# Output projection: weight units recut by row chunks, output turns reordered, attention part accumulated in two halves over four PSUM banks

A Trainium2 kernel in raw Bass, reviewed for correctness before it was run.

## The reference

~~~python
import jax, jax.numpy as jnp
from jax import lax
import numpy as np
D_MODEL = 1024
BATCH = 1
SEQ = 512
DEPTH = 2
ATT_WIDTH = D_MODEL // 2
ATT_HEADS = 8
HEAD_DIM = ATT_WIDTH // ATT_HEADS
Q_BLOCK = 128
GMLP_WIDTH = D_MODEL // 4
GMLP_GROUPS = 4
GMLP_GROUP_DIM = GMLP_WIDTH // GMLP_GROUPS
CHUNK = 128
CONV_WIDTH = D_MODEL // 4
CONV_GROUPS = 4
CONV_K = 3
MIX_WIDTH = ATT_WIDTH + GMLP_WIDTH + CONV_WIDTH
SPLIT_SIZES = (ATT_WIDTH, ATT_WIDTH, ATT_WIDTH, ATT_HEADS,
               GMLP_WIDTH, GMLP_WIDTH,
               CONV_WIDTH, CONV_WIDTH, CONV_WIDTH)
IN_COLS = sum(SPLIT_SIZES)
PEER_HEADS = 8
N_KEYS = 128
N_EXPERTS = N_KEYS * N_KEYS
PEER_TOPK = 16
D_KEY = 256
D_HALF = D_KEY // 2
PEER_CHUNK = 128
EPS = 1e-6
kernel_name = "hybrid_fox_gmlp_conv_peer"
def rmsnorm(x, g):
    x32 = x.astype(jnp.float32)
    y = x32 * lax.rsqrt(jnp.mean(x32 * x32, axis=-1, keepdims=True) + EPS)
    return (y * g.astype(jnp.float32)).astype(x.dtype)
def forgetting_attention(q, k, v, cum_logf):
    Bn, S, H, dh = q.shape
    nq = S // Q_BLOCK
    scale = dh ** -0.5
    kh = k.transpose(0, 2, 1, 3)
    vh = v.transpose(0, 2, 1, 3)
    Fk = cum_logf.transpose(0, 2, 1)
    qb = q.reshape(Bn, nq, Q_BLOCK, H, dh).transpose(1, 0, 3, 2, 4)
    Fq = Fk.reshape(Bn, H, nq, Q_BLOCK).transpose(2, 0, 1, 3)
    key_pos = jnp.arange(S)
    def block(args):
        q_blk, fq_blk, i = args
        q_pos = i * Q_BLOCK + jnp.arange(Q_BLOCK)
        logits = jnp.einsum('bhqd,bhkd->bhqk', q_blk, kh).astype(jnp.float32) * scale
        logits = logits + fq_blk[..., :, None] - Fk[..., None, :]
        mask = key_pos[None, :] <= q_pos[:, None]
        logits = jnp.where(mask, logits, -1e30)
        p = jax.nn.softmax(logits, axis=-1).astype(vh.dtype)
        return jnp.einsum('bhqk,bhkd->bhqd', p, vh)
    out = lax.map(block, (qb, Fq, jnp.arange(nq)))
    return out.transpose(1, 0, 3, 2, 4).reshape(Bn, S, H * dh)
def chunked_gmlp(zu, zv, sgu_g, w_spatial, b_spatial):
    Bn, S, _ = zu.shape
    u = jax.nn.gelu(zu)
    v = jax.nn.gelu(zv).reshape(Bn, S, GMLP_GROUPS, GMLP_GROUP_DIM)
    v = rmsnorm(v, sgu_g.reshape(GMLP_GROUPS, GMLP_GROUP_DIM))
    v = v.reshape(Bn, S // CHUNK, CHUNK, GMLP_GROUPS, GMLP_GROUP_DIM)
    tril = jnp.tril(jnp.ones((CHUNK, CHUNK), dtype=bool))
    w = jnp.where(tril[None], w_spatial, jnp.zeros_like(w_spatial))
    mixed = jnp.einsum('gts,bcsgd->bctgd', w, v) + b_spatial.T[:, :, None]
    return u * mixed.reshape(Bn, S, GMLP_WIDTH)
def causal_shift(x, n):
    return jnp.pad(x, ((0, 0), (n, 0), (0, 0)))[:, :x.shape[1], :]
def short_gated_conv(h_in, gate_b, gate_c, conv_w):
    z = gate_c * h_in
    y = conv_w[0] * causal_shift(z, 2) + conv_w[1] * causal_shift(z, 1) + conv_w[2] * z
    return gate_b * y
def peer_ffn(h, w_query, sub_keys, expert_u, expert_v):
    Bn, S, D = h.shape
    T = Bn * S
    ht = h.reshape(T, D)
    q = (ht @ w_query).reshape(T, PEER_HEADS, D_KEY)
    s1 = jnp.einsum('thd,kd->thk', q[..., :D_HALF], sub_keys[0]).astype(jnp.float32)
    s2 = jnp.einsum('thd,kd->thk', q[..., D_HALF:], sub_keys[1]).astype(jnp.float32)
    v1, i1 = lax.top_k(s1, PEER_TOPK)
    v2, i2 = lax.top_k(s2, PEER_TOPK)
    cand = (v1[..., :, None] + v2[..., None, :]).reshape(T, PEER_HEADS, PEER_TOPK * PEER_TOPK)
    sc, ci = lax.top_k(cand, PEER_TOPK)
    e_idx = (jnp.take_along_axis(i1, ci // PEER_TOPK, axis=-1) * N_KEYS
             + jnp.take_along_axis(i2, ci % PEER_TOPK, axis=-1))
    gate = jax.nn.softmax(sc, axis=-1).astype(h.dtype)
    nc = T // PEER_CHUNK
    def chunk(args):
        xc, ec, gc = args
        a = jnp.einsum('chkd,cd->chk', expert_u[ec], xc)
        w = jax.nn.gelu(a) * gc
        return jnp.einsum('chk,chkd->cd', w, expert_v[ec])
    out = lax.map(chunk, (ht.reshape(nc, PEER_CHUNK, D),
                          e_idx.reshape(nc, PEER_CHUNK, PEER_HEADS, PEER_TOPK),
                          gate.reshape(nc, PEER_CHUNK, PEER_HEADS, PEER_TOPK)))
    return out.reshape(Bn, S, D)
def setup_inputs(seed: int = 0) -> dict:
    key = jax.random.key(seed)
    ks = jax.random.split(key, 16)
    f32 = jnp.float32
    nrm = lambda k, shp: jax.random.normal(k, shp, dtype=f32)
    return {
        "x": nrm(ks[0], (BATCH, SEQ, D_MODEL)),
        "norm1_g": 1.0 + 0.05 * nrm(ks[1], (DEPTH, D_MODEL)),
        "w_in": nrm(ks[2], (DEPTH, D_MODEL, IN_COLS)) * D_MODEL ** -0.5,
        "b_forget": 3.0 + 0.5 * nrm(ks[3], (DEPTH, ATT_HEADS)),
        "sgu_norm_g": 1.0 + 0.05 * nrm(ks[4], (DEPTH, GMLP_WIDTH)),
        "w_spatial": nrm(ks[5], (DEPTH, GMLP_GROUPS, CHUNK, CHUNK)) * CHUNK ** -0.5,
        "b_spatial": 1.0 + 0.1 * nrm(ks[6], (DEPTH, GMLP_GROUPS, CHUNK)),
        "conv_w": nrm(ks[7], (DEPTH, CONV_K, CONV_WIDTH)) * CONV_K ** -0.5,
        "mix_norm_g": 1.0 + 0.05 * nrm(ks[8], (DEPTH, MIX_WIDTH)),
        "w_out": nrm(ks[9], (DEPTH, MIX_WIDTH, D_MODEL)) * MIX_WIDTH ** -0.5,
        "norm2_g": 1.0 + 0.05 * nrm(ks[10], (DEPTH, D_MODEL)),
        "w_query": nrm(ks[11], (DEPTH, D_MODEL, PEER_HEADS * D_KEY)) * D_MODEL ** -0.5,
        "sub_keys": nrm(ks[12], (DEPTH, 2, N_KEYS, D_HALF)) * D_HALF ** -0.5,
        "expert_u": nrm(ks[13], (DEPTH, N_EXPERTS, D_MODEL)) * D_MODEL ** -0.5,
        "expert_v": nrm(ks[14], (DEPTH, N_EXPERTS, D_MODEL)) * PEER_HEADS ** -0.5,
        "final_g": 1.0 + 0.05 * nrm(ks[15], (D_MODEL,)),
    }
def reference(x, norm1_g, w_in, b_forget, sgu_norm_g, w_spatial, b_spatial, conv_w,
              mix_norm_g, w_out, norm2_g, w_query, sub_keys, expert_u, expert_v, final_g):
    Bn, S, _ = x.shape
    split_at = [int(s) for s in np.cumsum(SPLIT_SIZES)[:-1]]
    for l in range(DEPTH):
        h = rmsnorm(x, norm1_g[l])
        z = h @ w_in[l]
        zq, zk, zv, zf, gu, gv, c_in, c_b, c_c = jnp.split(z, split_at, axis=-1)
        logf = jax.nn.log_sigmoid((zf + b_forget[l]).astype(jnp.float32))
        cum_logf = jnp.cumsum(logf, axis=1)
        shp = (Bn, S, ATT_HEADS, HEAD_DIM)
        o_att = forgetting_attention(zq.reshape(shp), zk.reshape(shp), zv.reshape(shp), cum_logf)
        o_gmlp = chunked_gmlp(gu, gv, sgu_norm_g[l], w_spatial[l], b_spatial[l])
        o_conv = short_gated_conv(c_in, c_b, c_c, conv_w[l])
        g = mix_norm_g[l]
        mixed = jnp.concatenate([
            rmsnorm(o_att, g[:ATT_WIDTH]),
            rmsnorm(o_gmlp, g[ATT_WIDTH:ATT_WIDTH + GMLP_WIDTH]),
            rmsnorm(o_conv, g[ATT_WIDTH + GMLP_WIDTH:]),
        ], axis=-1)
        x = x + mixed @ w_out[l]
        h2 = rmsnorm(x, norm2_g[l])
        x = x + peer_ffn(h2, w_query[l], sub_keys[l], expert_u[l], expert_v[l])
    return rmsnorm(x, final_g)
_drawn_inputs = setup_inputs
def setup_inputs(seed=0):
    import zlib
    import numpy as np
    out = dict(_drawn_inputs(seed))
    spreads = {}
    factors = {}
    for name, (base, spread) in spreads.items():
        noise = np.random.default_rng([zlib.crc32(name.encode()), seed]).standard_normal(out[name].shape)
        drawn = base * np.exp(spread * noise) if base else spread * noise
        out[name] = __import__('jax').numpy.asarray(drawn.astype(out[name].dtype))
    for name, factor in factors.items():
        out[name] = (out[name] * factor).astype(out[name].dtype)
    return out
~~~

## The kernel before

This version passed the check below.

Parts that the change does not touch are left out, as marked.

~~~python
from contextlib import ExitStack
from itertools import accumulate
import concourse.bass as bass
from concourse import mybir
ALU = mybir.AluOpType
ACT = mybir.ActivationFunctionType
AX = mybir.AxisListType
F32 = mybir.dt.float32
BF16 = mybir.dt.bfloat16
U32 = mybir.dt.uint32
P = 128
HALF = P // 2
EPS = 1e-6
NEG = -3.0e38
MASKED = -1e30
COLS = 256
PAIR = 512
NBUF = 9
UNITBUF = 3
RING = 4
GROUP = 1
BODY = 9
ACT_LAG, DVE_LAG, POOL_LAG = 5, 5, 10
ADD_AT = 1
NORM_STEPS = 12
GAP = 10
LEAST = 400
UNIT_LOAD = 1500
P_STEP, PV_STEP, OUT_STEP, AT_STEP, ATT_TAIL = 2, 4, 5, 6, 7
def trunk_kernel(nc, x_d, norm1_g, w_in, b_forget, sgu_g, w_spatial, b_spatial, conv_w, mix_g, w_out,
                 norm2_g, w_query, sub_keys, uv, final_g, out_d):
    L = norm1_g.shape[0]
    T, D = x_d.shape
    TILES = T // P
    DC = D // P
    H = b_forget.shape[1]
    AW = D // 2
    DH = AW // H
    GW = sgu_g.shape[1]
    GG = w_spatial.shape[2]
    GD = GW // GG
    CW = conv_w.shape[3] * P
    CC = CW // P
    AC = AW // P
    GC = GW // P
    KEYS = sub_keys.shape[3]
    NE = uv.shape[0] // L
    PH = w_query.shape[3] // 2 // P
    UNITS = 2 * PH
    K = 16
    SLOTS = PH * K
    HC = 2
    CHUNKS = PH // HC
    CS = HC * K
    SCALE = float(DH) ** -0.5
    O_Q, O_K, O_V = 0, AW, 2 * AW
    O_F = 3 * AW
    O_G = O_F + H
    O_C = O_G + 2 * GW
    runs = [[0], [1], list(range(2, TILES))], [list(range(a, a + 2)) for a in range(0, TILES, 2)]
    passes = [(l, tiles) for l in range(L) for tiles in runs[min(l, 1)]]
    NP = len(passes)
    MT = max(len(tiles) for _, tiles in passes)
    first_seq = [sum(len(tiles) for _, tiles in passes[:p]) for p in range(NP + 1)]
    tile_of = [t for _, tiles in passes for t in tiles]
    pass_of = [p for p, (_, tiles) in enumerate(passes) for t in tiles]
    def opens_layer(p):
        return p == 0 or passes[p - 1][0] != passes[p][0]
    def closes_layer(p):
        return p == NP - 1 or passes[p + 1][0] != passes[p][0]
    IN = (("G", 0), ("G", 1), ("CC", 0), ("CI", 0), ("CB", 0), ("V", 0), ("V", 1),
          ("Q", 0), ("Q", 1), ("K", 0), ("K", 1))
    N_OUT = D // COLS
    NQ = UNITS * P // COLS
    units = [("G", 0, 0), ("G", 0, 1), ("CC", 0, None), ("CI", 0, None), ("CB", 0, None)]
    units += [(name, 0, half) for name in "VQK" for half in range(2)]
    units += [("O", f, half) for half in (1, 0) for f in range(0, N_OUT, 2)]
    units += [("QY", c, half) for c in range(0, NQ, 2) for half in range(2)]
    NU = len(units)
    HALVES = len([u for u in units if u[0] != "O" and u[2] == 0])
    def token_major(name):
        return name in ("G", "V")
    def together(name, f, nt):
        return [(name, i) for i in range(nt)] if token_major(name) else [(name, f), (name, f + 1)]
    def turns_in(nt):
        order = []
        for name, f in IN:
            if name in ("CC", "CI", "CB"):
                order.append((name, f))
            elif f == 0:
                order += together(name, f, nt)
        return order
    OUT_PARTS = {"OC": (2, AC + GC, DC), "OG": (1, AC, AC + GC), "OA": (0, 0, AC)}
    out_order = [(name, f) for f in range(N_OUT) for name in ("OC", "OG")] + [("OA", f) for f in range(N_OUT)]
    def turns(p):
        nt = len(passes[p][1])
        order = [("T1", i, f) for i in range(nt) for f in range(2)] + [("ZF",)] + turns_in(nt) + [("GM",), ("CS",), ("GT",)]
        for s in range(nt * H + ATT_TAIL):
            order += [("S", s)] if s < nt * H else []
            order += [("P", s - P_STEP)] if P_STEP <= s < nt * H + P_STEP else []
            order += [("AT", s // H - 1)] if s >= H and s % H == AT_STEP else []
        order += out_order
        order += [("T2", i, f) for i in range(nt) for f in range(2)]
        return order + [("QY", c) for c in range(NQ)]
    place, at = {}, 0
    for p in range(NP):
        for key in turns(p):
            place[p, key] = at
            at += 1
    def turn(p, *key):
        return place[p, key]
    def unit_steps(nt):
        return 5 if nt > 1 else 3
    def out_steps(nt, name):
        return nt + 1 if name == "OA" else 1
    def tail_steps(nt):
        return 2 * unit_steps(nt) + 2
    def scores_at(p):
        return 2 * unit_steps(len(passes[p][1])) - 2 if p else 1
    def take_at(p):
        return 2 * unit_steps(len(passes[p][1])) - 2 if p else 2
    def steps_to_queries(p):
        nt = len(passes[p][1])
        return (2 * NORM_STEPS + 4 * nt + nt + len(IN) * unit_steps(nt) + 4 + 3 * (nt * H + ATT_TAIL)
                + N_OUT * sum(out_steps(nt, name) for name in OUT_PARTS))
    def step_weights(p):
        nt, tiles = len(passes[p][1]), passes[p][1]
        unit = [(2 * nt * DC * P - UNIT_LOAD) // unit_steps(nt)] * unit_steps(nt)
        w = [LEAST] * NORM_STEPS + [4 * P] * (2 * nt) + [LEAST] * GAP + [DC * P] * nt
        for _ in IN:
            w += unit
        w += [nt * GW, LEAST, LEAST, nt * GW]
        for s in range(nt * H + ATT_TAIL):
            keys = [(tiles[v // H] + 1) * P if 0 <= v < nt * H else 0 for v in (s, s - P_STEP, s - PV_STEP)]
            w += [2 * keys[0] + P, keys[1], keys[2]]
        for name, f in out_order:
            n = out_steps(nt, name)
            _, lo, hi = OUT_PARTS[name]
            w += [(nt * (hi - lo) * COLS - UNIT_LOAD * (hi - lo) // DC) // n] * n
        w += [LEAST] * NORM_STEPS + [4 * P] * (2 * nt) + [LEAST] * GAP
        for _ in range(NQ):
# ... lines 142 to 145 left out
    def pass_steps(p):
        return len(weights_of[p])
    sums_of = [list(accumulate(w)) for w in weights_of]
    def slots_of(p):
        return len(passes[p][1]) * SLOTS
    def first_slot(p):
        return first_seq[p] * SLOTS
    NSLOTS = first_slot(NP)
    def pace(p):
        if p <= 2 and len(passes[1][1]) == 1:
            split = (first_slot(2) - 20) * sums_of[1][-1] // (sums_of[1][-1] + sums_of[2][-1])
            return (0, split) if p == 1 else (split, first_slot(2) - 20)
        return first_slot(p - 1), first_slot(p) - 20
    def steps_done(n):
        total = pass_steps(0)
        for p in range(1, NP):
            a, b = pace(p)
            total += sum(v * (b - a) <= sums_of[p][-1] * min(max(n + 1 - a, 0), b - a) for v in sums_of[p])
        return total + max(n + 1 - first_slot(NP - 1), 0)
    def due(n):
        return steps_done(n) if n >= 0 else pass_steps(0)
    def route_at(r):
        seq = r // CHUNKS
        if seq in first_seq and r % CHUNKS == 0:
            return CS * r - 18, 2
        p = pass_of[seq]
# ... lines 172 to 181 left out
    with ctx:
        def sb(name, shape, dt=F32):
            return ctx.enter_context(nc.sbuf_tensor(name, shape, dt))
        def sem(name):
            return ctx.enter_context(nc.semaphore(name))
        banks = [ctx.enter_context(nc.psum_tensor(f"bank{n}", [P, 512], F32)) for n in range(RING)]
        heads = [ctx.enter_context(nc.psum_tensor(f"heads{n}", [P, 512], F32)) for n in range(2)]
        acc = [ctx.enter_context(nc.psum_tensor(f"acc{n}", [P, 512], F32)) for n in range(2)]
# ... lines 190 to 280 left out
        s_mask = sem("spatial_mask_done")
        s_unit = [sem(f"unit{n}_loaded") for n in range(UNITBUF)]
        s_wf = sem("forget_weights_loaded")
        s_half = sem("first_rows_multiplied")
        s_scored = sem("scores_in_psum")
        s_taken = sem("scores_taken")
# ... lines 287 to 323 left out
        def wait_free(eng, p, *key):
            n = turn(p, *key)
            if n >= RING:
                eng.wait_ge(free[n % RING], n // RING)
            return banks[n % RING]
        def is_full(ins, p, *key):
            ins.then_inc(full[turn(p, *key) % RING], 1)
        def is_free(ins, p, *key):
            ins.then_inc(free[turn(p, *key) % RING], 1)
        def wait_freed(eng, p, *key):
            n = turn(p, *key)
            eng.wait_ge(free[n % RING], n // RING + 1)
        def unit_no(p, *key):
            return p * NU + units.index(key)
        def wait_unit_used(eng, p, name, f, half):
            if name != "O" and half == 0:
                before = [u for u in units[:units.index((name, f, half))] if u[0] != "O" and u[2] == 0]
                eng.wait_ge(s_half, HALVES * p + len(before) + 1)
                return
            if name == "O":
                key = ("OA" if half == 0 else "OG", f + 1)
            else:
                key = (name, f) if half is None else together(name, f, len(passes[p][1]))[-1]
            n = turn(p, *key)
            eng.wait_ge(full[n % RING], n // RING + 1)
        def wait_unit(eng, p, *key):
            n = unit_no(p, *key)
            eng.wait_ge(s_unit[n % UNITBUF], 16 * (n // UNITBUF + 1))
            if key[2] is None:
                return wring[n % UNITBUF][:].rearrange("p (c n) -> p c n", c=DC)
            return wring[n % UNITBUF][:].rearrange("p (c n) -> p c n", c=DC // 2)
        squares_before = [4 * first_seq[p] for p in range(NP + 1)]
        def idle(n):
            for _ in range(n):
                yield 1
        def part(done, total, steps):
            return done * steps // total > (done - 1) * steps // total
        def all_steps(dense, last_norms):
            for p in range(NP):
                yield from dense(p)
            yield from last_norms(NP - 1)
        def advance(work, n, count):
            for _ in range(n):
                if next(work, None) is None:
                    return
                count[0] += 1
        block = ctx.enter_context(nc.Block())
        @block.sync
        def _(sp):
            def load_unit(p, name, f, half):
                l, n = passes[p][0], unit_no(p, name, f, half)
                if n >= UNITBUF:
                    wait_unit_used(sp, (n - UNITBUF) // NU, *units[(n - UNITBUF) % NU])
                if name == "O":
                    w, o = w_out, 0
                elif name == "QY":
                    w, o = w_query, 0
                else:
                    w, o = w_in, {"G": O_G, "CC": O_C + 2 * CW, "CI": O_C, "CB": O_C + CW, "V": O_V, "Q": O_Q, "K": O_K}[name]
                width = COLS if half is None else PAIR
                rows = slice(0, DC) if half is None else slice(half * DC // 2, (half + 1) * DC // 2)
                sp.dma_start(wring[n % UNITBUF][:].rearrange("p (c n) -> p c n", n=width),
                             w[l, :, rows, o + f * COLS:o + f * COLS + width]).then_inc(s_unit[n % UNITBUF], 16)
            def load_forget(p):
                if p:
                    m = turn(p - 1, "ZF")
                    sp.wait_ge(full[m % RING], m // RING + 1)
                sp.dma_start(wf[:], w_in[passes[p][0], :, :, O_F:O_F + H]).then_inc(s_wf, 16)
            def load_layer(p):
                l = passes[p][0]
                if p:
                    m = turn(p - 1, "GM")
                    sp.wait_ge(full[m % RING], m // RING + 1)
                    sp.wait_ge(s_scored, NQ * p)
                    sp.wait_ge(s_vn, p)
                sp.dma_start(wsp[:], w_spatial[l]).then_inc(s_layer, 16)
                sp.dma_start(sgu_b[:], sgu_g[l:l + 1, :].broadcast_to([P, GW])).then_inc(s_layer, 16)
# ... lines 401 to 408 left out
            for t in passes[0][1]:
                load_x(t)
            sp.dma_start(g1[:], norm1_g.rearrange("l (c p) -> p l c", p=P), allow_slow_non_contiguous=True).then_inc(s_const, 16)
            for p in range(NP):
                load_forget(p)
                for k, key in enumerate(units):
                    load_unit(p, *key)
                    if p == 0 and k == 0:
                        sp.dma_start(bf[:], b_forget.rearrange("l h -> h l"), allow_slow_non_contiguous=True).then_inc(s_const, 16)
                        sp.dma_start(mixg[:], mix_g.rearrange("l p c -> p l c")).then_inc(s_const, 16)
                        sp.dma_start(bsp[:], b_spatial.rearrange("l p g -> p l g")).then_inc(s_const, 16)
                        sp.dma_start(cw[:], conv_w.rearrange("l p a c -> p l a c")).then_inc(s_const, 16)
                    if k == UNITBUF - 1 and opens_layer(p):
                        load_layer(p)
                    if key == ("K", 0, 1) and opens_layer(p):
                        load_gain(p)
                    if p == 0 and key == ("O", 0, 1):
                        for t in range(TILES):
                            if t not in passes[0][1]:
                                load_x(t)
            sp.wait_ge(s_h, first_seq[NP])
            sp.dma_start(gain[:], final_g.rearrange("(a d) -> a d", a=1).broadcast_to([P, D])).then_inc(s_gain, 16)
            for t in range(TILES):
                sp.wait_ge(s_out, t + 1)
                sp.dma_start(out_d[t * P:(t + 1) * P, :], fin[:, t % MT, :]).then_inc(s_st[t % MT], 16)
            for t in range(MT):
                sp.wait_ge(s_st[t], 16 * len(range(t, TILES, MT)))
        @block.gpsimd
        def _(pool):
            nc.gpsimd.memset(ident[:], 0.0).then_inc(s_setup, 1)
            nc.gpsimd.memset(causal[:], 0.0).then_inc(s_setup, 1)
            nc.gpsimd.memset(ones[:], 1.0).then_inc(s_setup, 1)
            nc.gpsimd.memset(neghalf[:], -0.5).then_inc(s_setup, 1)
            nc.gpsimd.iota(iota[:], pattern=[[1, K]], base=0, channel_multiplier=0,
                           allow_small_or_imprecise_dtypes=True).then_inc(s_setup, 1)
            pool.wait_ge(s_setup, 5)
            nc.gpsimd.affine_select(out=ident[:], in_=ident[:], compare_op=ALU.not_equal, fill=1.0, base=0,
# ... lines 446 to 450 left out
            for j in range(2):
                own = slice(j * HALF, (j + 1) * HALF)
                pool.wait_ge(s_setup, 8 + j)
                nc.gpsimd.tensor_copy(identc[own, :], ident[own, own]).then_inc(s_setup, 1)
# ... lines 455 to 460 left out
            def dense(p):
                l, tiles = passes[p]
                nt = len(tiles)
                yield from idle(3)
                inverse_roots(r1[:, 0:nt])
# ... lines 466 to 477 left out
                yield from idle(3)
                for f in range(N_OUT):
                    yield from idle(sum(out_steps(nt, name) for name in OUT_PARTS))
                yield from idle(3)
                inverse_roots(r2[:, 0:nt])
# ... lines 483 to 511 left out
        def _(act):
            steps = [0]
            def step(ins):
                steps[0] += 1
                ins.then_inc(s_act, 1)
                act.wait_ge(s_act, steps[0])
            def bank_view(b, shape):
                n = 1
# ... lines 520 to 526 left out
            squared = [0]
            def square(src, out, total):
                if squared[0]:
                    act.wait_ge(s_sq, squared[0])
                squared[0] += 1
                nc.scalar.activation(out[:, 0:src.shape[1]], src, ACT.Square, accum_out=total).then_inc(s_sq, 1)
            def gate_exp(seq, c):
                act.wait_ge(s_gexp, chunk_no(seq, c) + 1)
                nc.scalar.activation(top, top, ACT.Exp).then_inc(s_sc, 1)
            roots = [0]
            def dense(p):
                l, tiles = passes[p]
                nt, t0, q0 = len(tiles), tiles[0], first_seq[p]
                N = nt * P
# ... lines 541 to 582 left out
                for s in range(nt * H + ATT_TAIL):
                    if s < nt * H:
                        i, h = s // H, s % H
                        W = (tiles[i] + 1) * P
# ... lines 587 to 680 left out
        def _(dve):
            V = nc.vector
            steps = [0]
            def step(ins):
                steps[0] += 1
                ins.then_inc(s_vec, 1)
                dve.wait_ge(s_vec, steps[0])
            roots = [0]
            def mean_square(dst, src, width):
                return V.tensor_scalar(dst, src, 1.0 / width, EPS, ALU.mult, ALU.add)
            def ask_roots(ins):
# ... lines 692 to 710 left out
            def topk_head(seq, h, k):
# ... lines 712 to 732 left out
                step(V.max_index(n[:, 8:16], v[:, 8:16], s))
            def expert_numbers(l, seq, c, lo, hi):
                n, k = hi - lo, slice(lo * K, hi * K)
                places, sel, self = tidx[:, lo:hi, :].rearrange("p h k -> p (h k)"), tsel[:, k], tself[:, k]
# ... lines 737 to 758 left out
                step(V.tensor_scalar(epart[:, 0, k], epart[:, 0, k], float(l * NE), None, ALU.add))
                V.tensor_copy(eidx[:, seq % 2, c * CS + lo * K:c * CS + hi * K], epart[:, 0, k]).then_inc(s_idx, n)
                dve.wait_ge(s_idx, HC * chunk_no(seq, c) + hi)
            def dense(p):
                l, tiles = passes[p]
                nt, t0, q0 = len(tiles), tiles[0], first_seq[p]
                N = nt * P
                done = squares_before[p]
                yield from idle(3)
                dve.wait_ge(s_sq, done + nt)
                ask_roots(mean_square(r1[:, 0:nt], ss[:, 0:nt], D))
                yield from idle(NORM_STEPS - 3)
# ... lines 771 to 787 left out
                F = Frow[:, t0 * P:t0 * P + N]
                last = unit_steps(nt) - 1
                for name, f in IN:
                    for e in range(unit_steps(nt)):
# ... lines 792 to 829 left out
                        if name == "CB" and e < CC:
                            y = y_cv[:, e, 0:N]
                            wait_freed(dve, p, "CI", 0)
                            step(V.tensor_scalar(y, zpad[:, e, 0:N], cw[:, l, 0, e:e + 1], None, ALU.mult))
                            step(V.scalar_tensor_tensor(out=y, in0=zpad[:, e, 1:N + 1], scalar=cw[:, l, 1, e:e + 1], in1=y,
                                                        op0=ALU.mult, op1=ALU.add))
                            step(V.scalar_tensor_tensor(out=y, in0=zpad[:, e, 2:N + 2], scalar=cw[:, l, 2, e:e + 1], in1=y,
                                                        op0=ALU.mult, op1=ALU.add))
                            if e == 1 and not closes_layer(p):
                                step(V.tensor_copy(carry[:], zpad[:, :, N:N + 2]))
                        if (name, e) == ("CB", last):
# ... lines 841 to 844 left out
                            wait_freed(dve, p, "CB", 0)
                            V.tensor_tensor(mixC[:, :, 0:N], y, mixg[:, l, AC + GC:DC].unsqueeze(2).broadcast_to([P, CC, N]),
                                            ALU.mult).then_inc(s_cv, 1)
                        yield 1
                b = wait_full(dve, p, "GM")
                for g in range(GG):
                    sl = slice(g * GD, (g + 1) * GD)
                    u = ug[:, 0:nt, sl]
                    ins = V.scalar_tensor_tensor(out=u, in0=b[:, 0:nt * GW].rearrange("p (i n) -> p i n", i=nt)[:, :, sl],
# ... lines 854 to 861 left out
                b = wait_full(dve, p, "GT")
                is_free(V.tensor_tensor(hT[:, AC:AC + GC, 0:N], b[:, 0:GC * N].rearrange("p (c n) -> p c n", c=GC),
                                        mixg[:, l, AC:AC + GC].unsqueeze(2).broadcast_to([P, GC, N]), ALU.mult), p, "GT")
                yield 1
                for s in range(nt * H + ATT_TAIL):
                    if s < nt * H:
                        W, d = (tiles[s // H] + 1) * P, s % 2
                        b = wait_full(dve, p, "S", s)
                        if s >= 2:
                            wait_freed(dve, p, "S", s - 2)
                        V.tensor_reduce(nmax[:, d:d + 1], b[:, 0:W], AX.X, ALU.max, negate=True).then_inc(s_nmax, 1)
                    if s >= H and s % H == OUT_STEP:
                        i = s // H - 1
                        if i == 0:
                            dve.wait_ge(s_sq, done + 2 * nt)
                        wait_freed(dve, p, "S", i * H + H - 1)
                        step(V.reciprocal(rinv[:, i * H:(i + 1) * H], rsum[:, i * H:(i + 1) * H]))
# ... lines 879 to 883 left out
                    if s == nt * H + ATT_TAIL - 1:
                        dve.wait_ge(s_sq, done + 3 * nt)
                        wait_freed(dve, p, "CS")
                        step(V.memset(rm, 1.0))
                        step(mean_square(rm[:, 0:nt], ssm[:, 0:nt], AW))
                        step(mean_square(rm[:, 2:2 + nt], ssm[:, 2:2 + nt], GW))
                        ask_roots(mean_square(rm[:, 4:4 + nt], ssm[:, 4:4 + nt], CW))
                    yield from (1, 1)
                    if s >= H and s % H == AT_STEP:
                        i = s // H - 1
                        b = wait_full(dve, p, "AT", i)
                        is_free(V.tensor_tensor(hT[:, 0:AC, i * P:(i + 1) * P], b[:].rearrange("p (c n) -> p c n", c=AC),
                                                mixg[:, l, 0:AC].unsqueeze(2).broadcast_to([P, AC, P]), ALU.mult),
                                p, "AT", i)
                    yield 1
                dve.wait_ge(s_rms, roots[0])
                for name, f in out_order:
                    cols, k = slice(f * COLS, (f + 1) * COLS), OUT_PARTS[name][0]
                    yield from idle(out_steps(nt, name) - 1)
                    b = wait_full(dve, p, name, f)
                    if name != "OC":
                        wait_freed(dve, p, "OC" if name == "OG" else "OG", f)
                    for i, t in enumerate(tiles):
                        xs = x[:, t, cols]
                        ins = V.scalar_tensor_tensor(out=xs, in0=b[:, i * COLS:(i + 1) * COLS],
                                                     scalar=rm[:, 2 * k + i:2 * k + i + 1], in1=xs,
                                                     op0=ALU.mult, op1=ALU.add)
                    is_free(ins, p, name, f)
                    if (name, f) == out_order[-1]:
                        wait_freed(dve, p, name, f)
                        dve.nop().then_inc(s_x, nt)
                    yield 1
                yield from idle(3)
                dve.wait_ge(s_sq, done + 4 * nt)
                ask_roots(mean_square(r2[:, 0:nt], ss2[:, 0:nt], D))
                yield from idle(3)
# ... lines 920 to 931 left out
            def add_experts(seq, t):
                dve.wait_ge(s_used, (seq + 1) * SLOTS)
                low, high = slice(0, HALF), slice(HALF, P)
                first, second = slice(0, D // 2), slice(D // 2, D)
                V.tensor_tensor(x[low, t, first], acc[0][low, :], x[low, t, first], ALU.add)
                V.tensor_tensor(x[high, t, second], acc[1][low, :], x[high, t, second], ALU.add)
# ... lines 938 to 959 left out
            for n in range(NSLOTS):
                seq, j = n // SLOTS, n % SLOTS
                for r in routes(n):
                    if n == route_at(r)[0]:
                        plan[r] = routing(passes[0][0] + r // CHUNKS // TILES, r // CHUNKS, r % CHUNKS)
                    for _ in range(route_at(r)[1]):
                        next(plan[r], None)
                advance(work, due(n - DVE_LAG) - count[0], count)
                dve.wait_ge(s_land[n % NBUF], 16 * (n // NBUF + 1))
                uu = arena[:, n % NBUF, 0:D]
                V.tensor_tensor_reduce(out=uu, in0=uu, in1=h_nat[:, seq % 3, :], scale=1.0, scalar=0.0,
                                       op0=ALU.mult, op1=ALU.add,
                                       accum_out=dots[:, n % BODY:n % BODY + 1]).then_inc(s_dot, 1)
                if j == ADD_AT and seq:
                    add_experts(seq - 1, tile_of[seq - 1])
            assert all(next(r, None) is None for r in plan.values())
# ... lines 976 to 980 left out
        def _(pe):
            def mm(out, lhsT, rhs, start, stop):
                return nc.tensor.matmul(out, lhsT, rhs, start=start, stop=stop)
            def dense(p):
                l, tiles = passes[p]
                nt, t0, q0 = len(tiles), tiles[0], first_seq[p]
                N = nt * P
                UN = nt * H
# ... lines 989 to 1010 left out
                def product(name):
                    w = wait_unit(pe, p, name, 0, None)
                    b = wait_free(pe, p, name, 0)
                    done, total = 0, 2 * DC
# ... lines 1015 to 1022 left out
                def pair(name, f):
                    keys = together(name, f, nt)
                    bs = [wait_free(pe, p, *key) for key in keys]
                    groups = 1 if token_major(name) else 2
                    order = [(half, k) for half in range(2) for k in range(len(keys))]
# ... lines 1028 to 1031 left out
                    for half, k in order:
                        w, b = wait_unit(pe, p, name, f, half), bs[k]
                        for j in range(groups):
                            for c in range(half * DC // 2, (half + 1) * DC // 2):
# ... lines 1036 to 1045 left out
                                elif (half, k, j, c) == (0, len(keys) - 1, groups - 1, DC // 2 - 1):
                                    ins.then_inc(s_half, 1)
                                if part(done, total, 2 * unit_steps(nt)):
                                    yield done
                for name, f in IN:
                    if name in ("CC", "CI", "CB"):
                        yield from product(name)
                    elif f == 0:
                        yield from pair(name, f)
                pe.wait_ge(s_vn, p + 1)
                pe.wait_ge(s_mask, l + 1)
                b = wait_free(pe, p, "GM")
                for i in range(nt):
                    for g in range(GG):
                        ins = mm(b[:, i * GW + g * GD:i * GW + (g + 1) * GD], wsp[:, g, :], vn[:, i, g * GD:(g + 1) * GD],
                                 True, True)
                is_full(ins, p, "GM")
                yield 1
                pe.wait_ge(s_cvsq, p + 1)
                b = wait_free(pe, p, "CS")
                for i in range(nt):
                    for c in range(CC):
                        ins = mm(b[:, i:i + 1], c_c[:, c, i * P:(i + 1) * P], ones[:, 0:1], c == 0, c == CC - 1)
                is_full(ins, p, "CS")
                yield 1
                yield 1
                pe.wait_ge(s_og, p + 1)
                b = wait_free(pe, p, "GT")
                for c in range(GC):
                    for i in range(nt):
                        ins = nc.tensor.transpose(b[:, c * N + i * P:c * N + (i + 1) * P], ug[:, i, c * P:(c + 1) * P],
                                                  ident[:])
                is_full(ins, p, "GT")
                yield 1
                for name in "VQK":
# ... lines 1081 to 1083 left out
                for s in range(UN + ATT_TAIL):
                    if s < UN:
                        i, h = s // H, s % H
                        W = (tiles[i] + 1) * P
                        r = slice((h % 2) * DH, (h % 2) * DH + DH)
                        b = wait_free(pe, p, "S", s)
                        mm(b[:, 0:W], qT[r, h // 2, i * P:(i + 1) * P], kT[r, h // 2, 0:W], True, False)
                        mm(b[:, 0:W], ident[0:H, h:h + 1].broadcast_to([H, P]), Frow[:, 0:W], False, False)
                        is_full(mm(b[:, W - P:W], ident16[:], causal[:], False, True), p, "S", s)
                    yield 1
                    if P_STEP <= s < UN + P_STEP:
# ... lines 1095 to 1097 left out
                        for c in range(tiles[v // H] + 1):
                            ins = nc.tensor.transpose(b[:, c * P:(c + 1) * P], prob[:, v % 2, c * P:(c + 1) * P], ident[:])
                        is_full(ins, p, "P", v)
                    yield 1
                    if PV_STEP <= s < UN + PV_STEP:
                        w = s - PV_STEP
                        i, h = w // H, w % H
                        wait_freed(pe, p, "P", w)
                        if h == 0 and q0 + i >= 2:
                            pe.wait_ge(s_oh, q0 + i - 1)
                        nk = tiles[i] + 1
                        for c in range(nk):
                            ins = mm(heads[(q0 + i) % 2][:, h * DH:(h + 1) * DH], probT[:, w % 2, c * P:(c + 1) * P],
                                     v_nat[:, c, h * DH:(h + 1) * DH], c == 0, c == nk - 1)
                        ins.then_inc(s_pv, 1)
                    if s >= H and s % H == AT_STEP:
                        i = s // H - 1
                        pe.wait_ge(s_oh, q0 + i + 1)
                        b = wait_free(pe, p, "AT", i)
                        for c in range(AC):
                            ins = nc.tensor.transpose(b[:, c * P:(c + 1) * P], o_att[:, i, c * P:(c + 1) * P], ident[:])
                        is_full(ins, p, "AT", i)
                    yield 1
                wait_freed(pe, p, "GT")
                pe.wait_ge(s_cv, p + 1)
                for name, f in out_order:
                    _, lo, hi = OUT_PARTS[name]
                    w = wait_unit(pe, p, "O", f // 2 * 2, 0 if name == "OA" else 1)
                    if (name, f) == ("OA", 0):
                        for i in range(nt):
                            wait_freed(pe, p, "AT", i)
                    b = wait_free(pe, p, name, f)
                    done, total = 0, (hi - lo) * nt
                    for i in range(nt):
                        for c in range(lo, hi):
                            src = mixC[:, c - AC - GC, i * P:(i + 1) * P] if name == "OC" else hT[:, c, i * P:(i + 1) * P]
                            ins = mm(b[:, i * COLS:(i + 1) * COLS], src, w[:, c % AC, f % 2 * COLS:(f % 2 + 1) * COLS],
                                     c == lo, c == hi - 1)
                            done += 1
                            if done == total:
                                is_full(ins, p, name, f)
                            if part(done, total, out_steps(nt, name)):
                                yield 1
                yield from idle(NORM_STEPS)
                for i in range(nt):
                    pe.wait_ge(s_h, q0 + i + 1)
                    for f in range(2):
                        b = wait_free(pe, p, "T2", i, f)
                        for c in range(4):
                            col = (f * 4 + c) * P
                            ins = nc.tensor.transpose(b[:, c * P:(c + 1) * P], h_nat[:, (q0 + i) % 3, col:col + P], ident[:])
                        is_full(ins, p, "T2", i, f)
                        yield 1
                yield from idle(GAP)
                for i in range(nt):
                    for f in range(2):
                        wait_freed(pe, p, "T2", i, f)
                def unit_scores(c):
# ... lines 1156 to 1159 left out
                    for i in range(nt):
                        for u in range(2):
                            ins = mm(b[:, (2 * i + u) * KEYS:(2 * i + u + 1) * KEYS],
                                     qy[:, c % 2, u * N + i * P:u * N + (i + 1) * P], keysT[:, u, :], True, True)
                    ins.then_inc(s_scored, 1)
                if opens_layer(p):
                    pe.wait_ge(s_layer, 16 * 3 * (l + 1))
                for c in range(0, NQ, 2):
                    e = 0
                    for _ in pair("QY", c):
                        e += 1
                        if p == 0 and c == 0 and e == unit_steps(nt) + 1:
                            unit_scores(0)
                        elif c and e - scores_at(p) in (0, 1) and (p, c - 2 + e - scores_at(p)) != (0, 0):
                            unit_scores(c - 2 + e - scores_at(p))
                        yield 1
# ... lines 1176 to 1184 left out
            for n in range(NSLOTS):
                advance(work, due(n) - count[0], count)
                seq, j = n // SLOTS, n % SLOTS
                if j == 0 and seq:
                    pe.wait_ge(s_xe, seq)
                pe.wait_ge(s_dg, n + 1)
                for rows in range(2):
                    for f in range(2):
                        own = slice(rows * HALF, (rows + 1) * HALF)
                        cols = rows if f == 0 else 1 - rows
                        ins = nc.tensor.matmul(acc[rows][cols * HALF:(cols + 1) * HALF, :], diag[own, n % NBUF, :],
                                               arena[own, n % NBUF, D + f * 512:D + (f + 1) * 512],
                                               start=j == 0, stop=j == SLOTS - 1, skip_group_check=True)
                ins.then_inc(s_used, 1)
            advance(work, 10 ** 6, count)
            assert count[0] == sum(pass_steps(p) for p in range(NP)), count
def kernel(x, norm1_g, w_in, b_forget, sgu_norm_g, w_spatial, b_spatial, conv_w, mix_norm_g, w_out,
# ... lines 1202 to 1208 left out
    L, D = norm1_g.shape
# ... lines 1210 to 1228 left out
    for name, a in arrays.items():
        a = np.ascontiguousarray(a)
        fed[f"in_{name}"] = a
        args.append(nc.dram_tensor(f"in_{name}", a.shape, mybir.dt.from_np(a.dtype), kind="ExternalInput").ap())
    out = nc.dram_tensor("out_0", arrays["x"].shape, F32, kind="ExternalOutput").ap()
# ... lines 1234 to 1237 left out
~~~

## The change

The output projection's weights are now loaded as four units of two row chunks by all 1024 columns, instead of four half-row by half-column blocks. The convolution and gating parts each need one unit and run first. The attention part uses two units: its first half leaves partial sums for all four column blocks in the four ring banks, and its second half completes them. Each ring slot can be released as soon as its own part has been multiplied. Step counts stay the same, and the Vector engine's consuming steps are moved to where the new order finishes each block.

~~~diff
--- before.py
+++ after.py
@@ -71,14 +71,16 @@
     IN = (("G", 0), ("G", 1), ("CC", 0), ("CI", 0), ("CB", 0), ("V", 0), ("V", 1),
           ("Q", 0), ("Q", 1), ("K", 0), ("K", 1))
     N_OUT = D // COLS
     NQ = UNITS * P // COLS
+    def shares_banks(name, f, half):
+        return f == 0 if name == "O" else half == 0
     units = [("G", 0, 0), ("G", 0, 1), ("CC", 0, None), ("CI", 0, None), ("CB", 0, None)]
     units += [(name, 0, half) for name in "VQK" for half in range(2)]
-    units += [("O", f, half) for half in (1, 0) for f in range(0, N_OUT, 2)]
+    units += [("O", k, None) for k in (3, 2, 0, 1)]
     units += [("QY", c, half) for c in range(0, NQ, 2) for half in range(2)]
     NU = len(units)
-    HALVES = len([u for u in units if u[0] != "O" and u[2] == 0])
+    HALVES = len([u for u in units if shares_banks(*u)])
     def token_major(name):
         return name in ("G", "V")
     def together(name, f, nt):
         return [(name, i) for i in range(nt)] if token_major(name) else [(name, f), (name, f + 1)]
@@ -90,9 +92,9 @@
             elif f == 0:
                 order += together(name, f, nt)
         return order
     OUT_PARTS = {"OC": (2, AC + GC, DC), "OG": (1, AC, AC + GC), "OA": (0, 0, AC)}
-    out_order = [(name, f) for f in range(N_OUT) for name in ("OC", "OG")] + [("OA", f) for f in range(N_OUT)]
+    out_order = [(name, f) for name in ("OC", "OG", "OA") for f in range(N_OUT)]
     def turns(p):
         nt = len(passes[p][1])
         order = [("T1", i, f) for i in range(nt) for f in range(2)] + [("ZF",)] + turns_in(nt) + [("GM",), ("CS",), ("GT",)]
         for s in range(nt * H + ATT_TAIL):
@@ -112,8 +114,11 @@
     def unit_steps(nt):
         return 5 if nt > 1 else 3
     def out_steps(nt, name):
         return nt + 1 if name == "OA" else 1
+    def att_ends(nt):
+        steps = N_OUT * out_steps(nt, "OA")
+        return [-(-steps * (N_OUT + f + 1) // (2 * N_OUT)) - 1 for f in range(N_OUT)]
     def tail_steps(nt):
         return 2 * unit_steps(nt) + 2
     def scores_at(p):
         return 2 * unit_steps(len(passes[p][1])) - 2 if p else 1
@@ -335,21 +340,23 @@
             eng.wait_ge(free[n % RING], n // RING + 1)
         def unit_no(p, *key):
             return p * NU + units.index(key)
         def wait_unit_used(eng, p, name, f, half):
-            if name != "O" and half == 0:
-                before = [u for u in units[:units.index((name, f, half))] if u[0] != "O" and u[2] == 0]
+            if shares_banks(name, f, half):
+                before = [u for u in units[:units.index((name, f, half))] if shares_banks(*u)]
                 eng.wait_ge(s_half, HALVES * p + len(before) + 1)
                 return
             if name == "O":
-                key = ("OA" if half == 0 else "OG", f + 1)
+                key = ({3: "OC", 2: "OG", 1: "OA"}[f], N_OUT - 1)
             else:
                 key = (name, f) if half is None else together(name, f, len(passes[p][1]))[-1]
             n = turn(p, *key)
             eng.wait_ge(full[n % RING], n // RING + 1)
         def wait_unit(eng, p, *key):
             n = unit_no(p, *key)
             eng.wait_ge(s_unit[n % UNITBUF], 16 * (n // UNITBUF + 1))
+            if key[0] == "O":
+                return wring[n % UNITBUF][:].rearrange("p (c n) -> p c n", c=2)
             if key[2] is None:
                 return wring[n % UNITBUF][:].rearrange("p (c n) -> p c n", c=DC)
             return wring[n % UNITBUF][:].rearrange("p (c n) -> p c n", c=DC // 2)
         squares_before = [4 * first_seq[p] for p in range(NP + 1)]
@@ -379,10 +386,12 @@
                 elif name == "QY":
                     w, o = w_query, 0
                 else:
                     w, o = w_in, {"G": O_G, "CC": O_C + 2 * CW, "CI": O_C, "CB": O_C + CW, "V": O_V, "Q": O_Q, "K": O_K}[name]
-                width = COLS if half is None else PAIR
+                width = D if name == "O" else COLS if half is None else PAIR
                 rows = slice(0, DC) if half is None else slice(half * DC // 2, (half + 1) * DC // 2)
+                if name == "O":
+                    rows, f = slice(2 * f, 2 * f + 2), 0
                 sp.dma_start(wring[n % UNITBUF][:].rearrange("p (c n) -> p c n", n=width),
                              w[l, :, rows, o + f * COLS:o + f * COLS + width]).then_inc(s_unit[n % UNITBUF], 16)
             def load_forget(p):
                 if p:
@@ -421,9 +430,9 @@
                     if k == UNITBUF - 1 and opens_layer(p):
                         load_layer(p)
                     if key == ("K", 0, 1) and opens_layer(p):
                         load_gain(p)
-                    if p == 0 and key == ("O", 0, 1):
+                    if p == 0 and key == ("O", 3, None):
                         for t in range(TILES):
                             if t not in passes[0][1]:
                                 load_x(t)
             sp.wait_ge(s_h, first_seq[NP])
@@ -898,9 +907,10 @@
                     yield 1
                 dve.wait_ge(s_rms, roots[0])
                 for name, f in out_order:
                     cols, k = slice(f * COLS, (f + 1) * COLS), OUT_PARTS[name][0]
-                    yield from idle(out_steps(nt, name) - 1)
+                    if name == "OA":
+                        yield from idle(att_ends(nt)[f] - (att_ends(nt)[f - 1] + 1 if f else 0))
                     b = wait_full(dve, p, name, f)
                     if name != "OC":
                         wait_freed(dve, p, "OC" if name == "OG" else "OG", f)
                     for i, t in enumerate(tiles):
@@ -1119,26 +1129,38 @@
                         is_full(ins, p, "AT", i)
                     yield 1
                 wait_freed(pe, p, "GT")
                 pe.wait_ge(s_cv, p + 1)
-                for name, f in out_order:
-                    _, lo, hi = OUT_PARTS[name]
-                    w = wait_unit(pe, p, "O", f // 2 * 2, 0 if name == "OA" else 1)
-                    if (name, f) == ("OA", 0):
+                for name, k in (("OC", 3), ("OG", 2)):
+                    w = wait_unit(pe, p, "O", k, None)
+                    for f in range(N_OUT):
+                        b = wait_free(pe, p, name, f)
                         for i in range(nt):
-                            wait_freed(pe, p, "AT", i)
-                    b = wait_free(pe, p, name, f)
-                    done, total = 0, (hi - lo) * nt
-                    for i in range(nt):
-                        for c in range(lo, hi):
-                            src = mixC[:, c - AC - GC, i * P:(i + 1) * P] if name == "OC" else hT[:, c, i * P:(i + 1) * P]
-                            ins = mm(b[:, i * COLS:(i + 1) * COLS], src, w[:, c % AC, f % 2 * COLS:(f % 2 + 1) * COLS],
-                                     c == lo, c == hi - 1)
-                            done += 1
-                            if done == total:
-                                is_full(ins, p, name, f)
-                            if part(done, total, out_steps(nt, name)):
-                                yield 1
+                            for c in range(2):
+                                src = mixC[:, c, i * P:(i + 1) * P] if name == "OC" else hT[:, AC + c, i * P:(i + 1) * P]
+                                ins = mm(b[:, i * COLS:(i + 1) * COLS], src, w[:, c, f * COLS:(f + 1) * COLS], c == 0, c == 1)
+                        is_full(ins, p, name, f)
+                        yield 1
+                for i in range(nt):
+                    wait_freed(pe, p, "AT", i)
+                done, total, bs = 0, N_OUT * nt * AC, {}
+                for half in range(2):
+                    w = wait_unit(pe, p, "O", half, None)
+                    for f in range(N_OUT):
+                        if half == 0:
+                            bs[f] = wait_free(pe, p, "OA", f)
+                        for i in range(nt):
+                            for c in range(2):
+                                ins = nc.tensor.matmul(bs[f][:, i * COLS:(i + 1) * COLS], hT[:, 2 * half + c, i * P:(i + 1) * P],
+                                                       w[:, c, f * COLS:(f + 1) * COLS], start=(half, i, c) == (0, 0, 0),
+                                                       stop=(half, i, c) == (1, nt - 1, 1), skip_group_check=True)
+                                done += 1
+                                if (half, i, c) == (1, nt - 1, 1):
+                                    is_full(ins, p, "OA", f)
+                                elif (half, f, i, c) == (0, N_OUT - 1, nt - 1, 1):
+                                    ins.then_inc(s_half, 1)
+                                if part(done, total, N_OUT * out_steps(nt, "OA")):
+                                    yield 1
                 yield from idle(NORM_STEPS)
                 for i in range(nt):
                     pe.wait_ge(s_h, q0 + i + 1)
                     for f in range(2):
~~~

## The check

The check is the build for the chip, then a run in the instruction-level simulator with its race detector on. The run must end, and the outputs must be finite and agree with the reference within bounds. The ways it can end:

A. it passes
B. a data race: two accesses to the same memory (SBUF, PSUM or DRAM) that nothing orders, a PSUM bank conflict among them
C. a semaphore race: a wait that different increments can meet, or an increment or clear that is not ordered with a wait and can change what the wait sees
D. deadlock or hang: instructions wait on each other for ever, whether the build finds the cycle, the simulator stops, or the run times out
E. NaN or inf turns up in an output or on the way
F. wrong values: finite, but they differ from the reference by more than the check allows
G. a read of memory that was never written or still holds another tile's data, or an access out of bounds
H. the build refuses the kernel: no space, an operand or instruction that the hardware rules do not allow, or a check of the builder such as low-precision accumulation
I. the chip stops the program with an error

## The review, before the run

Sizes: `N_OUT`=4, `AC`=4, `DC`=8, `RING`=4, `UNITBUF`=3, `NQ`=8. Passes hold `nt`=1 or 2 tiles.

**Weight units.** The index order is G 0-1, CC/CI/CB 2-4, V/Q/K 5-10, O3 11, O2 12, O0 13, O1 14, QY 15-22, so `NU` stays 23. An O unit is 2×1024 = 2048 floats per partition, the same as 8×256 or 4×512.
- In `rows, f = slice(2 * f, 2 * f + 2), 0` the right side is evaluated first, and `n` was already taken from the original `f`. The column offset becomes 0 and `width` is `D`.
- `wait_unit` returns a `c=2` view. Rows 6-7 meet `mixC[:, c]`, rows 4-5 meet `hT[:, AC + c]`, and rows 0-3 meet `hT[:, 2 * half + c]`. All agree with the old products.

**Ring slot reuse.**
- O1 overwrites K half 1's successor slot, O3's, after `full` of OC 3.
- QY(0,0) follows OG 3, QY(0,1) follows `s_half`, and QY(2,0) follows OA 3. Each signal sits on the last matmul that reads the old unit, and PE completes matmuls in order.
- No cycle appears: O0 needs only K half 1 used, and O1 needs only OC 3.

**`s_half`.** `shares_banks` selects G, V, Q, K, O0 and four QY units, so `HALVES` = 9. PE increments 4 + 1 + 4 = 9 times per pass in that order. O0 waits for 9p+5 and the first QY for 9p+6. Both match. PE is the only incrementer, and the `elif` keeps this increment apart from `is_full`.

**PSUM banks.** `out_order` is now OC 0-3, OG 0-3, OA 0-3, and PE calls `wait_free` in exactly that order. The total number of turns is unchanged, so other turns keep their banks.
- OA f takes the bank of OG f, which DVE frees without needing any OA result. Holding all four banks between halves therefore blocks nothing.
- T2 asks for OA 0's bank only after the OA work.

**Accumulation, the place that deserves the least trust.** With `nt`=2, two 256-column regions share one bank across both halves. Only `(half, i, c) == (0, 0, 0)` sets `start`.
- By the Trainium skill's PSUM page, that clears the bits of the whole bank in the quadrants written. Tile 1's first matmul then finds clear bits and overwrites.
- Half 1 adds to both regions. A `start` per tile would have destroyed tile 0's sum; the code avoids that.
- `stop` comes once, on the last matmul of the bank, with `skip_group_check=True`. DVE reads only after `is_full` on that same matmul.
- Expert matmuls that run in between write `acc`, which are other banks.

**Step alignment.** OA has 4(nt+1) steps, 8 or 12, over 16nt matmuls.
- PE finishes OA f at `done` = 2nt(5+f), in step floor((done−1)·steps/total). That is 4,5,6,7 for `nt`=1 and 7,8,10,11 for `nt`=2.
- `att_ends` gives exactly these values.
- DVE idles 4,0,0,0 or 7,0,1,0 plus four yields, so 8 or 12 in all. OC and OG each take one step on both engines.
- PE's final count assertion and the pool's idle totals still hold, and DVE never asks for a bank in an earlier step than PE fills it.

**Updates of `x`.** For each f, OG waits for OC's free and OA waits for OG's free. `out_order[-1]` is still ("OA", 3), so `s_x` is raised after the same last write.

**Operands.** `wait_freed(pe, p, "GT")` and `s_cv` still precede OG and OC, and the AT waits precede OA. A later overwrite of `mixC` or `hT` follows OA 3's `full`, which is after every read of them.

**Other program points.** `load_x` stays on the first O unit, index 11. Step weights use the same total and the same per-step values, because OC and OG weigh the same.

**Numerics.** The sum over c is still 0..3 per output, and `x` still adds OC, OG, OA per column. No reordering of rounding is visible, so the top-k choices should not move.

Remaining doubt lies in left-out lines that might depend on the old unit keys, and in the check's view of the open two-region group. `pair` already carries sums across weight halves with `groups` = 2 in one bank, so this use is not new.

Chances: A 91%, B 2%, C 1%, D 2%, E 0.5%, F 1.5%, G 0.5%, H 1%, I 0.5%.

Forecast: A

## The result

The version passed the check. It also gave the right result on a Trainium2 chip.

## An earlier try

An earlier version of this change deadlocked:

~~~text
DeadlockException: Deadlock detected!
simulate(): machine quiescent with 34 timeline(s) still parked — deadlock:
  core 0 I-115: parked on SemWait { wait: SyncWait { sync_type: semaphore, id: 113, ant_name: Some("first_rows_multiplied"), wait_mode: sem_ge_imm, wait_value: Some(10), wait_reg: None }, receive_overhead_ns: 0 }
  core 0 I-13927: parked on SemWait { wait: SyncWait { sync_type: semaphore, id: 126, ant_name: Some("square_summed"), wait_mode: sem_ge_imm, wait_value: Some(5), wait_reg: None }, receive_overhead_ns: 7 }
  core 0 I-13929: parked on DeviceAcquire { device: Engine { engine: DVE, component: WAIT_STAGE }, role: OTHER, parts: DeviceParts { mask: 65535, mode: 0 } }
  core 0 I-13930: parked on DeviceAcquire { device: Engine { engine: DVE, component: WAIT_STAGE }, role: OTHER, parts: DeviceParts { mask: 65535, mode: 0 } }
  core 0 I-13932: parked on DeviceAcquire { device: Engine { engine: DVE, component: WAIT_STAGE }, role: OTHER, parts: DeviceParts { mask: 65535, mode: 0 } }
  core 0 I-13934: parked on DeviceAcquire { device: Engine { engine: DVE, component: WAIT_STAGE }, role: OTHER, parts: DeviceParts { mask: 65535, mode: 0 } }
[cut]
~~~

From that version to this one:

~~~diff
--- before.py
+++ after.py
@@ -425,19 +425,19 @@
                     if p == 0 and k == 0:
                         sp.dma_start(bf[:], b_forget.rearrange("l h -> h l"), allow_slow_non_contiguous=True).then_inc(s_const, 16)
                         sp.dma_start(mixg[:], mix_g.rearrange("l p c -> p l c")).then_inc(s_const, 16)
                         sp.dma_start(bsp[:], b_spatial.rearrange("l p g -> p l g")).then_inc(s_const, 16)
                         sp.dma_start(cw[:], conv_w.rearrange("l p a c -> p l a c")).then_inc(s_const, 16)
                     if k == UNITBUF - 1 and opens_layer(p):
                         load_layer(p)
                     if key == ("K", 0, 1) and opens_layer(p):
                         load_gain(p)
-                    if p == 0 and key == ("O", 0, 1):
+                    if p == 0 and key == ("O", 3, None):
                         for t in range(TILES):
                             if t not in passes[0][1]:
                                 load_x(t)
             sp.wait_ge(s_h, first_seq[NP])
             sp.dma_start(gain[:], final_g.rearrange("(a d) -> a d", a=1).broadcast_to([P, D])).then_inc(s_gain, 16)
             for t in range(TILES):
                 sp.wait_ge(s_out, t + 1)
                 sp.dma_start(out_d[t * P:(t + 1) * P, :], fin[:, t % MT, :]).then_inc(s_st[t % MT], 16)
             for t in range(MT):
~~~

## Which parts matter

Each of these was run through the same check:

- the change without its part at lines 902 to 1140 (from `yield from idle(out_steps(nt, name) - 1)`) of the kernel before: was refused by the build ("ValueError: ('O', 0, 1) is not in list /   line 370, in all_steps: yield from dense(p) /   line 1134, in dense: w = wait_unit(pe, p, "O", f // 2 * 2, 0 if name == "OA" else 1)")

## Why

The largest hazard is a silent condition on a unit key. Under the new `units`, the old `key == ("O", 0, 1)` matches nothing, so SP would never call `load_x` for tiles outside `passes[0]`. The earlier try differs by that one line and deadlocked.

The semaphore values agree with this. `runs` makes pass 1 the single tile 1, and `squares_before[1]` is 4. The parked wait for `square_summed` at 5, by its name a wait on `s_sq`, therefore fits `dve.wait_ge(s_sq, done + nt)` at the start of pass 1, and the instructions printed after it are parked on the Vector engine (DVE). The missing load belongs to pass 0 in SP's stream. SP itself is ahead of that place, at the load of pass 1's fourth unit. That load waits for `first_rows_multiplied` at 9·1 + 0 + 1 = 10, the use of pass 1's first G unit. The holder is no later instruction of a cycle: the load was never issued. That ACT and PE were stuck behind the missing tile is inferred, because their waits for `x` are left out.

The same trace bears on `s_half`. SP had already passed the waits for three pass 1 unit loads, one of which needs a count of nine. With the Vector engine still at the start of pass 1, pass 1's first G unit had presumably not been multiplied, so the nine increments of `HALVES` came from pass 0, with the new O units in place. Without the new `ins.then_inc(s_half, 1)` on the last matmul of the attention part's first half, pass 0 would have only eight in its code. SP would already wait at pass 0's load of QY(0,1) for a fifth that needs that same load (not run).

Accumulation holds because of `start=(half, i, c) == (0, 0, 0)`. Two tiles share a bank as two 256-column regions. The Trainium skill's PSUM page says the opening matmul clears the written-bits of the whole bank on the quadrants it writes, and later ones overwrite where a bit is clear and add where it is set. Tile 1's first product therefore overwrites, and half 1 adds to both regions. A `start` for each tile would clear tile 0's bits, so half 1 would replace tile 0's first-half sum (not run). Passes with one tile would not show it.

The ring holds because `out_order` now lists four OC, four OG and four OA turns, and PE claims banks in that order. OA f inherits the bank of OG f, whose release needs no OA result. All four banks can therefore stay held between halves. `is_full` sits only on the last matmul of each OA bank.

Weight slots are safe because each signal in `wait_unit_used` is on the last reader: OC 3 for unit 3, OG 3 for unit 2, `s_half` for unit 0 and OA 3 for unit 1. None needs the load that waits on it.

The step schedule matches by count. PE completes the OA banks in steps 4, 5, 6, 7 for one tile and 7, 8, 10, 11 for two, and `att_ends` gives the same. Keeping the old `idle(out_steps(nt, name) - 1)` would make DVE ask for OA 0 several steps early. Whether the lags between engines would absorb that was not run.

The run without the part at lines 902 to 1140 was refused because `('O', 0, 1) is not in list`. It shows that units and PE consumer must change together. It stops before simulation, so it says nothing about the start flag or `att_ends`.

## On a chip

A simulator pass leaves open whether the hardware's written-bits let a group with two regions in one bank survive from one weight half to the next; the PSUM page of the Trainium skill describes measured behaviour that fits the code's single `start`. Here the reported right result on a Trainium2 chip agrees with it, though no chip run with a different flag is shown.

## The review in hindsight

The forecast was right. The step that matters most beside the earlier try is "`load_x` stays on the first O unit, index 11": it looked at a program point outside the projection that compares against an O unit's key, which the change renamed, and that comparison decided between pass and deadlock. The bank argument ("A `start` per tile would have destroyed tile 0's sum") and the worked step numbers closed the other main risks from the code.

Two wordings are loose. "O0 waits for 9p+5 and the first QY for 9p+6" names the wrong waiter: those values mark the use of those units, and SP waits for them at the loads three units later, QY(0,1) and QY(2,1). "K half 1's successor slot, O3's" is muddled too; O1 reuses O3's slot and O0 reuses that of K half 1. Neither changes a count or the conclusion.

## What to carry to other kernels

When the keys of a work list change shape, search for every comparison with an old key. A lookup such as `units.index` stops the build, but an `==` test that never matches silently drops its action; here that was a load, and the loss showed up as a deadlock far away. When a PSUM group is split so that several regions of one bank stay open across weight loads, check which matmul is issued first in each 32-partition quadrant of that bank and that no later one there has a start, since a second start clears the bits of the other regions in the quadrants it writes; check also that the regions use disjoint columns.
